# A change to a kernel

A Trainium2 kernel in Tile. Each change is traced through the code before it is run; then its result is given, and at the end why.

## The reference

~~~python
import jax, jax.numpy as jnp
from jax import lax
import numpy as np
D_MODEL = 1024
BATCH = 1
SEQ = 1024
DEPTH = 1
POOL_WIDTH = 512
POOL_WINDOWS = (2, 4, 8, 16)
N_POOL_GROUPS = len(POOL_WINDOWS)
POOL_GROUP = POOL_WIDTH // N_POOL_GROUPS
N_Q_HEADS = 8
N_KV_HEADS = 2
HEAD_DIM = 64
Q_GROUP = N_Q_HEADS // N_KV_HEADS
Q_WIDTH = N_Q_HEADS * HEAD_DIM
KV_WIDTH = N_KV_HEADS * HEAD_DIM
WINDOW = 128
BLOCK = 128
N_BRANCHES = 2
IN_WIDTH = POOL_WIDTH + Q_WIDTH + 2 * KV_WIDTH + N_BRANCHES * D_MODEL
D_FF = ((8 * D_MODEL + 3 * 256 - 1) // (3 * 256)) * 256
EPS = 1e-6
kernel_name = "hybrid_pool_swa_gated_encoder"
def rms_norm(x, gain):
    xf = x.astype(jnp.float32)
    y = xf * lax.rsqrt(jnp.mean(xf * xf, axis=-1, keepdims=True) + EPS)
    return (y * gain.astype(jnp.float32)).astype(x.dtype)
def alibi_slopes():
    h = jnp.arange(1, N_Q_HEADS + 1, dtype=jnp.float32)
    return jnp.exp2(-8.0 * h / N_Q_HEADS)
def multiscale_pool(z, w_group, scale):
    B, S, _ = z.shape
    zf = z.astype(jnp.float32)
    cs = jnp.pad(jnp.cumsum(zf, axis=1), ((0, 0), (1, 0), (0, 0)))
    t = jnp.arange(S)
    outs = []
    for g, w in enumerate(POOL_WINDOWS):
        sl = slice(g * POOL_GROUP, (g + 1) * POOL_GROUP)
        lo = jnp.clip(t - w // 2, 0, S)
        hi = jnp.clip(t + w // 2, 0, S)
        csg = cs[..., sl]
        count = (hi - lo).astype(jnp.float32)[None, :, None]
        mean = (csg[:, hi] - csg[:, lo]) / count
        outs.append(mean - zf[..., sl])
    d = jnp.stack(outs, axis=2).astype(z.dtype)
    y = jnp.einsum("bsgc,gcd->bsgd", d, w_group).reshape(B, S, POOL_WIDTH)
    return y * scale
def band_blocks(t, nb):
    B = t.shape[0]
    t = jnp.pad(t, ((0, 0), (BLOCK, BLOCK), (0, 0), (0, 0)))
    t = t.reshape(B, nb + 2, BLOCK, N_KV_HEADS, HEAD_DIM)
    return jnp.concatenate([t[:, :-2], t[:, 1:-1], t[:, 2:]], axis=2)
def windowed_gqa(q, k, v, sink):
    B, S, _ = q.shape
    nb = S // BLOCK
    qb = (q * (HEAD_DIM ** -0.5)).reshape(B, nb, BLOCK, N_KV_HEADS, Q_GROUP, HEAD_DIM)
    kb = band_blocks(k.reshape(B, S, N_KV_HEADS, HEAD_DIM), nb)
    vb = band_blocks(v.reshape(B, S, N_KV_HEADS, HEAD_DIM), nb)
    scores = jnp.einsum("bnqhgd,bnkhd->bnhgqk", qb, kb).astype(jnp.float32)
    a = jnp.arange(BLOCK)[:, None]
    c = jnp.arange(3 * BLOCK)[None, :]
    absdist = jnp.abs(a - c + BLOCK)
    kpos = (jnp.arange(nb)[:, None] - 1) * BLOCK + jnp.arange(3 * BLOCK)[None, :]
    kvalid = (kpos >= 0) & (kpos < S)
    mask = (absdist <= WINDOW)[None, :, :] & kvalid[:, None, :]
    slopes = alibi_slopes().reshape(N_KV_HEADS, Q_GROUP)[:, :, None, None]
    scores = scores - slopes * absdist.astype(jnp.float32)
    scores = jnp.where(mask[None, :, None, None, :, :], scores, -jnp.inf)
    sink_l = sink.astype(jnp.float32).reshape(N_KV_HEADS, Q_GROUP)[:, :, None, None]
    m = jnp.maximum(jnp.max(scores, axis=-1, keepdims=True), sink_l)
    p = jnp.exp(scores - m)
    denom = jnp.sum(p, axis=-1, keepdims=True) + jnp.exp(sink_l - m)
    p = (p / denom).astype(v.dtype)
    out = jnp.einsum("bnhgqk,bnkhd->bnqhgd", p, vb)
    return out.reshape(B, S, Q_WIDTH)
def setup_inputs(seed: int = 0) -> dict:
    key = jax.random.key(seed)
    ks = jax.random.split(key, 16)
    f32 = jnp.float32
    def dense(k, shape, fan_in):
        return jax.random.normal(k, shape, f32) * (fan_in ** -0.5)
    def gain(k, shape):
        return 1.0 + 0.05 * jax.random.normal(k, shape, f32)
    return {
        "x": jax.random.normal(ks[0], (BATCH, SEQ, D_MODEL), f32),
        "norm_mix": gain(ks[1], (DEPTH, D_MODEL)),
        "w_in": dense(ks[2], (DEPTH, D_MODEL, IN_WIDTH), D_MODEL),
        "w_pool_group": dense(ks[3], (DEPTH, N_POOL_GROUPS, POOL_GROUP, POOL_GROUP), POOL_GROUP),
        "pool_scale": gain(ks[4], (DEPTH, POOL_WIDTH)),
        "sink": 0.5 * jax.random.normal(ks[5], (DEPTH, N_Q_HEADS), f32),
        "w_pool_branch": dense(ks[6], (DEPTH, POOL_WIDTH, D_MODEL), POOL_WIDTH),
        "w_attn_branch": dense(ks[7], (DEPTH, Q_WIDTH, D_MODEL), Q_WIDTH),
        "w_out": dense(ks[8], (DEPTH, D_MODEL, D_MODEL), D_MODEL),
        "norm_ffn": gain(ks[9], (DEPTH, D_MODEL)),
        "w_ffn_gate": dense(ks[10], (DEPTH, D_MODEL, D_FF), D_MODEL),
        "w_ffn_up": dense(ks[11], (DEPTH, D_MODEL, D_FF), D_MODEL),
        "w_ffn_down": dense(ks[12], (DEPTH, D_FF, D_MODEL), D_FF),
        "norm_final": gain(ks[13], (D_MODEL,)),
    }
def reference(x, norm_mix, w_in, w_pool_group, pool_scale, sink, w_pool_branch,
              w_attn_branch, w_out, norm_ffn, w_ffn_gate, w_ffn_up, w_ffn_down, norm_final):
    splits = [POOL_WIDTH,
              POOL_WIDTH + Q_WIDTH,
              POOL_WIDTH + Q_WIDTH + KV_WIDTH,
              POOL_WIDTH + Q_WIDTH + 2 * KV_WIDTH,
              POOL_WIDTH + Q_WIDTH + 2 * KV_WIDTH + D_MODEL]
    h = x
    for l in range(DEPTH):
        u = rms_norm(h, norm_mix[l])
        proj = u @ w_in[l]
        z_pool, q, k, v, g_pool, g_attn = jnp.split(proj, splits, axis=-1)
        y_pool = multiscale_pool(z_pool, w_pool_group[l], pool_scale[l]) @ w_pool_branch[l]
        y_attn = windowed_gqa(q, k, v, sink[l]) @ w_attn_branch[l]
        merged = jax.nn.sigmoid(g_pool) * y_pool + jax.nn.sigmoid(g_attn) * y_attn
        h = h + merged @ w_out[l]
        u = rms_norm(h, norm_ffn[l])
        h = h + (jax.nn.silu(u @ w_ffn_gate[l]) * (u @ w_ffn_up[l])) @ w_ffn_down[l]
    return rms_norm(h, norm_final)
_drawn_inputs = setup_inputs
def setup_inputs(seed=0):
    import zlib
    import numpy as np
    out = dict(_drawn_inputs(seed))
    spreads = {}
    factors = {'sink': 8.0}
    for name, (base, spread) in spreads.items():
        noise = np.random.default_rng([zlib.crc32(name.encode()), seed]).standard_normal(out[name].shape)
        drawn = base * np.exp(spread * noise) if base else spread * noise
        out[name] = __import__('jax').numpy.asarray(drawn.astype(out[name].dtype))
    for name, factor in factors.items():
        out[name] = (out[name] * factor).astype(out[name].dtype)
    return out
~~~

## The kernel

This version passes the check below. Parts that the changes do not touch are left out, as marked.

~~~python
from contextlib import ExitStack
import concourse.bass as bass
import concourse.tile as tile
from concourse import mybir
from concourse.masks import make_identity
from concourse._compat import with_exitstack
F32 = mybir.dt.float32
F32R = mybir.dt.float32r
I32 = mybir.dt.int32
AF = mybir.ActivationFunctionType
ALU = mybir.AluOpType
P = 128
S = 1024
D = 1024
KT = D // P
NT = S // P
HALF = 512
POOL_WINDOWS = (2, 4, 8, 16)
NH = 8
HD = 64
FF = 2816
NF = FF // P
EPS = 1e-6
NEG = -3.0e38
C_Q = 512
C_K = 1024
C_V = 1152
C_G = 1280
# ... lines 29 to 35 stand in the diff
    nc = tc.nc
    x, out = x[0], out[0]
    w_in, w_out = w_in[0], w_out[0]
    w_pb, w_ab = w_pool_branch[0], w_attn_branch[0]
    w_g, w_u, w_d = w_ffn_gate[0], w_ffn_up[0], w_ffn_down[0]
    const = ctx.enter_context(tc.tile_pool(name="const", bufs=1))
    wpool = ctx.enter_context(tc.tile_pool(name="wpool", bufs=1))
    psum = ctx.enter_context(tc.tile_pool(name="psum", bufs=8, space=bass.MemoryType.PSUM))
    dram = ctx.enter_context(tc.tile_pool(name="dram", bufs=1, space=bass.MemoryType.DRAM))
    h_dram = dram.tile([S, D], F32, name="h_dram")
    g_dram = dram.tile([2 * D, S], F32, name="g_dram")
    act_dram = dram.tile([SPILL * P, S], F32, name="act_dram")
    q_dram = dram.tile([2 * P, S], F32, name="q_dram")
    a_dram = dram.tile([512, S], F32, name="a_dram")
    p_dram = dram.tile([512, S], F32, name="p_dram")
# ... lines 51 to 54 left out
    def split(src, hi, lo, scale=None, eng=None):
        if scale is None:
            ins = nc.scalar.copy(out=hi, in_=src)
            (eng or nc.vector).tensor_tensor(out=lo, in0=src, in1=as32(hi), op=ALU.subtract)
        else:
            ins = nc.scalar.activation(out=hi, in_=src, func=AF.Copy, scale=scale)
            nc.vector.scalar_tensor_tensor(out=lo, in0=src, scalar=scale, in1=as32(hi),
                                           op0=ALU.mult, op1=ALU.subtract)
# ... lines 63 to 71 left out
    def split_chunk(src, eng=None):
        hi = wpool.tile([P, 512], F32R, tag="whi", bufs=4, name="whi")
        lo = wpool.tile([P, 512], F32R, tag="wlo", bufs=4, name="wlo")
        if len(src.shape) == 3:
            split(src, hi.rearrange("p (k c) -> p k c", c=P), lo.rearrange("p (k c) -> p k c", c=P), eng=eng)
        else:
            split(src, hi, lo, eng=eng)
        return hi, lo
    def ahead(n):
        for _ in range(n):
            if len(ready) < len(specs):
                ready.append(specs[len(ready)]())
    def weights():
        i = state["used"]
        if i == len(ready):
            ahead(1)
        state["used"] = i + 1
        got, ready[i] = ready[i], None
        return got
    ORDER = ("P1", "P2", "P5", "P6", "P7", "P3", "P4")
    A_OF = {"P1": "A11", "P2": "A12", "P3": "S4", "P4": "A22", "P5": "S1", "P6": "S2", "P7": "S3"}
    BANK = {"P1": "Z", "P2": "Z", "P5": "X", "P3": "X", "P7": "Y", "P4": "Y", "P6": "W"}
    blocks = {}
    def block_weights(w, c0, unit, prod, kind, eng):
        if (prod == "P2" and kind != "whole") or (prod == "P1" and kind == "early"):
            return split_chunk(load_cols(w, 0 if prod == "P1" else 4, c0, P), eng)
        if prod == ("P5" if kind == "early" else "P1"):
            both = [load_cols(w, 4 * i, c0) for i in range(2)]
            blocks[unit] = [[both[i][:, :, s * P:(s + 1) * P] for s in range(2)] for i in range(2)]
# ... lines 101 to 104 left out
        if prod == "P1":
            return split_chunk(b11)
        if prod == "P2":
            return split_chunk(b21)
        if prod == "P5":
            return split_chunk(less(b11, b12, b11))
        if prod == "P6":
            return split_chunk(less(b11, b22, b11))
        if prod == "P7":
            return split_chunk(less(b12, b22, b12))
        if prod == "P3":
            return split_chunk(b22)
        return split_chunk(less(b21, b21, b11))
    def queue_products(sequence, columns, kinds, eng_of=lambda unit: None):
        for unit, prod in sequence:
            specs.append(lambda unit=unit, prod=prod: block_weights(
                *columns(unit), unit, prod, kinds.get(unit, "whole"), eng_of(unit)))
    psb, sb = {}, {}
    def product(unit, prod, combos, tile_of, dest, result, cols=slice(0, HALF), w=None):
        wh, wl = w or weights()
        key = (unit, BANK[prod])
        opening = prod not in ("P2", "P3", "P4")
        if opening and key not in psb:
            psb[key] = bank(BANK[prod])
        ps = psb[key][:, cols]
        hi, lo = combos[A_OF[prod]]
        for k in range(4):
            c = slice(k * P, (k + 1) * P)
            for i, (wt, at) in enumerate(((wh, hi), (wh, lo), (wl, hi))):
                nc.tensor.matmul(ps, wt[:, c], at[:, k, cols], start=opening and k == 0 and i == 0,
                                 stop=k == 3 and i == 2, skip_group_check=not opening)
        add = dict(op=ALU.add)
# ... lines 137 to 140 left out
        elif prod == "P2":
            if cols.stop == HALF:
                result(unit, 0, 0, psb[key])
        elif prod == "P5":
            sb[unit, "s5"] = tile_of("s5", unit)
            nc.scalar.copy(out=sb[unit, "s5"], in_=ps)
        elif prod == "P6":
            nc.vector.tensor_tensor(out=sb[unit, "s1"], in0=ps, in1=sb[unit, "s1"], **add)
        elif prod == "P7":
            t = tile_of("t3", unit)
            nc.vector.tensor_tensor(out=t, in0=ps, in1=sb[unit, "s1"], **add)
            out = dest(unit, 1, 1) or t
            nc.gpsimd.tensor_tensor(out=out, in0=t, in1=sb[unit, "s5"], **add)
            result(unit, 1, 1, out)
        elif prod == "P3":
            out = dest(unit, 0, 1) or sb[unit, "s5"]
            nc.vector.tensor_tensor(out=out, in0=ps, in1=sb[unit, "s1"], **add)
            result(unit, 0, 1, out)
        else:
            out = dest(unit, 1, 0) or sb[unit, "s1"]
            nc.vector.tensor_tensor(out=out, in0=ps, in1=sb[unit, "s1"], **add)
            result(unit, 1, 0, out)
    def mm3(ps, wh, wl, xh, xl, first, last):
        nc.tensor.matmul(ps, wh, xh, start=first, stop=False)
        nc.tensor.matmul(ps, wh, xl, start=False, stop=False)
        nc.tensor.matmul(ps, wl, xh, start=False, stop=last)
    warm = const.tile([P, 1], F32, name="warm")
# ... lines 168 to 171 left out
    gain = const.tile([P, D], F32, name="gain_mix", tag="gain", bufs=1)
# ... lines 173 to 190 left out
    def half_of(half):
        return slice(half * HALF, (half + 1) * HALF)
# ... lines 193 to 206 left out
    big = tc.alloc_tile_pool(name="big", bufs=2, side="right")
    u_rest = tc.alloc_tile_pool(name="u_rest", bufs=1, side="right")
    combos = {}
    a1 = [big.tile([P, 8, HALF], F32R, tag="big", name="a1") for _ in range(2)]
    for i, name in enumerate(("A11", "A12")):
        combos[name] = tuple(t[:, 4 * i:4 * i + 4] for t in a1)
    for name in ("S1", "S2", "S3", "S4", "A22"):
        combos[name] = tuple(u_rest.tile([P, 4, HALF], F32R, name="%s_%s" % (name, p)) for p in ("hi", "lo"))
    st = tc.alloc_tile_pool(name="st", bufs=1, side="right")
    later = []
    def in_tile(tag, unit):
        pool = const if tag == "c11" else st if tag == "s1" else later[0]
        return pool.tile([P, HALF], F32, tag=tag, bufs={"s1": 4, "c11": 1}.get(tag, 2), name=tag)
    zt, qq, kkh, kkl = {}, {}, {}, {}
    vv = {}
    def in_dest(unit, row, col):
        if unit in ("z01", "z23"):
            g = 2 * (unit == "z23") + col
            return zt[g][:, PAD + row * HALF:PAD + (row + 1) * HALF]
        return None
    def in_result(unit, row, col, src):
        sl = half_of(row)
        if unit[0] == "g":
            j = 2 * unit[1] + col
            out = in_tile("c11", unit) if (row, col) == (0, 0) else src
            nc.scalar.activation(out=out, in_=src, func=AF.Sigmoid)
            nc.sync.dma_start(out=g_dram[j * P:(j + 1) * P, sl], in_=out)
        elif unit in ("z01", "z23"):
            if (row, col) == (0, 0):
                nc.scalar.copy(out=in_dest(unit, 0, 0), in_=src)
        elif unit == "q23":
            out = src
            if (row, col) == (0, 0):
                out = in_tile("c11", unit)
                nc.scalar.copy(out=out, in_=src)
            nc.gpsimd.dma_start(out=q_dram[col * P:(col + 1) * P, sl], in_=out)
        elif unit == "q01":
            use_q(col, sl, src)
        elif col == 0:
            use_k(sl, src)
        else:
            use_v(row, src)
    def use_k(sl, src):
        for g in range(2):
            own = slice(g * HD, (g + 1) * HD)
            other = slice((1 - g) * HD, (2 - g) * HD)
            nc.scalar.copy(out=kkh[g][own, sl], in_=src[own])
            nc.scalar.copy(out=kkh[g][other, sl], in_=src[own])
            for o in (own, other):
                nc.vector.tensor_tensor(out=kkl[g][o, sl], in0=src[own], in1=as32(kkh[g][own, sl]), op=ALU.subtract)
    def use_v(row, src):
        ps = bank("vtp")
        for i in range(4):
            nc.tensor.transpose(out=ps[:, i * P:(i + 1) * P], in_=src[:, i * P:(i + 1) * P], identity=ident)
# ... lines 261 to 263 left out
    def use_q(j, sl, src):
        for i in range(2):
            own = slice(i * HD, (i + 1) * HD)
            other = slice((1 - i) * HD, (2 - i) * HD)
            q = qq[2 * j + i]
            nc.scalar.activation(out=q[own, sl], in_=src[own], func=AF.Copy, scale=HD ** -0.5)
            nc.vector.scalar_tensor_tensor(out=q[other, sl], in0=src[own], scalar=HD ** -0.5,
                                           in1=as32(q[own, sl]), op0=ALU.mult, op1=ALU.subtract)
    def in_product(unit, prod, **kw):
        product(unit, prod, combos, in_tile, in_dest, in_result, **kw)
    xin = tc.alloc_tile_pool(name="xin", bufs=1)
    xts = []
    def load_x(t):
        xt = xin.tile([P, D], F32, tag="xt", bufs=3, name="xt")
        for cs in ((half_of(0), half_of(1)) if t == 0 else (slice(0, D),)):
            nc.sync.dma_start(out=xt[:, cs], in_=x[t * P:(t + 1) * P, cs])
        if t == 0:
            nc.sync.dma_start(out=gain, in_=norm_mix[0:1, :].partition_broadcast(P))
        xts.append(xt)
    u_first = []
    def block_columns(t, u):
        ts = slice((t % 4) * P, (t % 4 + 1) * P)
        def to(name, src):
            ps = bank("tp")
            for k in range(4):
                nc.tensor.transpose(out=ps[:, k * P:(k + 1) * P], in_=src[:, k * P:(k + 1) * P], identity=ident)
            hi, lo = combos[name]
            split(ps.rearrange("p (k c) -> p k c", c=P), hi[:, :, ts], lo[:, :, ts])
        if t < 4:
            to("A11", u[:, half_of(0)])
            to("A12", u[:, half_of(1)])
            u_first.append(u)
            return
        u1, u2 = u[:, half_of(0)], u[:, half_of(1)]
        f1, f2 = u_first[t - 4][:, half_of(0)], u_first[t - 4][:, half_of(1)]
# ... lines 299 to 301 left out
        s = xin.tile([P, HALF], F32, tag="s", bufs=2, name="s")
        to("S1", combine(s, u1, u2, ALU.add))
# ... lines 304 to 311 left out
    for t in range(NT):
        xt = xts[t]
        junk = xin.tile([P, D], F32, tag="junk", bufs=1, name="junk")
        ssq = xin.tile([P, 1], F32, tag="ssq", bufs=2, name="ssq")
        if t == 0:
            sq2 = xin.tile([P, 2], F32, name="sq2")
            for i in range(2):
                nc.scalar.activation(out=junk[:, half_of(i)], in_=xt[:, half_of(i)], func=AF.Square,
                                     accum_out=sq2[:, i:i + 1])
            nc.vector.tensor_tensor(out=ssq, in0=sq2[:, 0:1], in1=sq2[:, 1:2], op=ALU.add)
# ... lines 322 to 324 left out
        ut = xin.tile([P, D], F32, tag="ut", bufs=6, name="ut")
        for cs in ((half_of(0), half_of(1)) if t == 0 else (slice(0, D),)):
            nc.vector.scalar_tensor_tensor(out=ut[:, cs], in0=xt[:, cs], scalar=rstd, in1=gain[:, cs],
                                           op0=ALU.mult, op1=ALU.mult)
# ... lines 329 to 331 left out
        if t == 0:
            ahead(2)
            load_x(2)
            ahead(2)
            load_x(3)
        if t == 1:
            w_first = [weights() for _ in range(4)]
        if t in (1, 3):
            for i in range(4):
                in_product(*sequence[i], cols=slice((t - 1) * P, (t + 1) * P), w=w_first[i])
            if t == 3:
                ahead(3)
        if t >= 4:
            in_product(*sequence[t])
# ... lines 346 to 351 stand in the diff
    nc.vector.tensor_scalar(out=nsink, in0=sink_b, scalar1=-1.0, scalar2=None, op0=ALU.mult)
    wg_raw = zp.tile([P, 4, P], F32, name="wg_raw")
    nc.sync.dma_start(out=wg_raw, in_=w_pool_group[0].rearrange("g c d -> c g d"))
    wg_hi = zp.tile([P, 4, P], F32R, name="wg_hi")
    wg_lo = zp.tile([P, 4, P], F32R, name="wg_lo")
    split(wg_raw, wg_hi, wg_lo)
    edge_n = zp.tile([P, 4, 2, PAD], F32, name="edge_n")
    edge_i = zp.tile([P, 4, 2, PAD], I32, name="edge_i")
    nc.gpsimd.memset(edge_i, 1)
    for g, w in enumerate(POOL_WINDOWS):
        nc.gpsimd.iota(edge_i[:, g, 0, :w // 2], pattern=[[1, w // 2]], base=w // 2, channel_multiplier=0)
        if w > 2:
            nc.gpsimd.iota(edge_i[:, g, 1, :w // 2 - 1], pattern=[[-1, w // 2 - 1]], base=w - 1,
                           channel_multiplier=0)
    nc.vector.tensor_copy(out=edge_n, in_=edge_i)
    nc.vector.reciprocal(out=edge_n, in_=edge_n)
    def z_tile(g):
        zt[g] = z = zp.tile([P, S + 2 * PAD], F32, tag="z", bufs=3, name="z")
        nc.gpsimd.memset(z[:, :PAD], 0.0)
        nc.gpsimd.memset(z[:, PAD + S:], 0.0)
    def windows(g):
        win, z = POOL_WINDOWS[g], zt[g]
        cur, span, length = z, 1, S + 2 * PAD
# ... lines 375 to 383 stand in the diff
        for e, t0, n in ends:
            nc.vector.tensor_tensor(out=edge[:, e, :n], in0=cur[:, lo + t0:lo + t0 + n],
# ... lines 386 to 391 stand in the diff
        for e, t0, n in ends:
# ... lines 393 to 400 stand in the diff
            p = zp.tile([P, HALF], F32, tag="p", bufs=2, name="p")
# ... lines 402 to 414 stand in the diff
            for g in range(2):
                kkh[g] = att.tile([P, S], F32R, tag="kkh", bufs=2, name="kkh")
                kkl[g] = att.tile([P, S], F32R, tag="kkl", bufs=2, name="kkl")
            for h in range(4):
# ... lines 419 to 427 stand in the diff
            u_rest.release()
    def queue_maps(w):
        for j in range(0, KT, 2):
            box = {}
# ... lines 432 to 465 stand in the diff
        nc.sync.dma_start(out=raw, in_=q_dram[h * P:(h + 1) * P, :])
        for i in range(2):
            qq[4 + 2 * h + i] = (att2 if h == 0 else att).tile([P, S], F32R, tag="qq", bufs=2 if h == 0 else 4,
                                                             name="qq")
# ... lines 470 to 485 stand in the diff
        return bias
    def scores(g, n, bias):
        j0, j1 = max(0, n - 1), min(NT - 1, n + 1)
# ... lines 489 to 496 stand in the diff
            nc.tensor.matmul(ps[:, :W], q, kkh[g][:, keys], start=True, stop=False)
            nc.tensor.matmul(ps[:, :W], q, kkl[g][:, keys], start=False, stop=True)
# ... lines 499 to 509 stand in the diff
        nc.scalar.activation(out=se, in_=se, func=AF.Exp)
# ... lines 511 to 521 stand in the diff
        pt = []
        for jj in range(nj):
            ps = bank("pt")
            for i in range(4):
                nc.tensor.transpose(out=ps[:, i * P:(i + 1) * P], in_=s[:, i, jj * P:(jj + 1) * P],
                                    identity=ident)
            hi = sm.tile([P, 512], F32R, tag="pth", bufs=3, name="pth")
            lo = sm.tile([P, 512], F32R, tag="ptl", bufs=3, name="ptl")
            split(ps, hi, lo)
            pt.append((hi, lo))
        return pt
    def values(unit, pt):
        g, n, j0, nj, s = unit
        ps = bank("pv")
        for jj in range(nj):
# ... lines 537 to 601 stand in the diff
        raw = raw_tile()
        nc.sync.dma_start(out=raw, in_=w_out[k * P:(k + 1) * P, :])
        split(raw, *wo[k])
    gain2 = const.tile([P, D], F32, tag="gain", bufs=1, name="gain_ffn")
    nc.scalar.dma_start(out=gain2, in_=norm_ffn[0:1, :].partition_broadcast(P))
    def split_merged(t, parts=1):
        mh = wo_a.tile([P, KT, P], F32R, tag="mh", bufs=2, name="mh")
        ml = wo_a.tile([P, KT, P], F32R, tag="ml", bufs=2, name="ml")
        for i in range(parts):
# ... lines 611 to 629 stand in the diff
        xt = op.tile([P, D], F32, tag="xt", bufs=2, name="xt2")
        nc.sync.dma_start(out=xt, in_=x[t * P:(t + 1) * P, :])
        return xt
    def finish(u2, t):
        ts = slice((t % 4) * P, (t % 4 + 1) * P)
        def emit(b, pv):
            nc.scalar.copy(out=merged[t // 4][:, 4 * b:4 * b + 4, ts], in_=pv)
            if t < 4:
                hi, lo = combos["A1%d" % (b + 1)]
                split(pv, hi[:, :, ts], lo[:, :, ts])
        transposed(u2, emit)
    xt = load_x2(0)
    for k in range(WO_A, KT):
        prep_wo(k)
    pend = None
    for t in range(NT):
# ... lines 646 to 649 left out
        ps = [bank("wo0"), bank("wo1")]
        for k in range(KT):
            wh, wl = wo[k]
            for i, (mt, wt) in enumerate(((mh, wh), (mh, wl), (ml, wh))):
                for n in range(2):
                    nc.tensor.matmul(ps[n], mt[:, k], wt[:, half_of(n)],
                                     start=k == 0 and i == 0, stop=k == KT - 1 and i == 2)
        for n in range(2):
            nc.vector.tensor_tensor(out=hx[:, half_of(n)], in0=ps[n], in1=hx[:, half_of(n)], op=ALU.add)
        nc.gpsimd.dma_start(out=h_dram[t * P:(t + 1) * P, :], in_=hx)
        u2 = op.tile([P, D], F32, tag="u2", bufs=2, name="u2")
# ... lines 661 to 663 left out
        nc.vector.scalar_tensor_tensor(out=u2, in0=hx, scalar=rstd, in1=gain2, op0=ALU.mult, op1=ALU.mult)
        if pend is not None:
# ... lines 666 to 669 left out
    f_kinds = {("f",) + u: "early" for u in FU[:2 * EARLY]}
# ... lines 671 to 675 left out
    ahead(3)
    def u_block(name):
        for k in range(4):
            hi, lo = (t[:, k] for t in combos[name])
            a11, a12, a21, a22 = (merged[r][:, 4 * i + k] for r in range(2) for i in range(2))
            s = a22
            if name == "S1":
                nc.vector.tensor_tensor(out=s, in0=a21, in1=s, op=ALU.add)
# ... lines 684 to 690 left out
            split(s, hi, lo)
    DN_ORDER = ("P1", "P5", "P2", "P7", "P6", "P4", "P3")
# ... lines 693 to 695 left out
    def load_down(i, c, k, prod):
# ... lines 697 to 699 left out
        nc.sync.dma_start(out=raws[i, c, prod, k][:, :n],
                          in_=w_d[f * P:(f + n) * P, half_of(c)].rearrange("(f p) c -> p f c", p=P))
# ... lines 702 to 705 left out
    def down_operands(prod, k):
        (a11, a21), (a12, a22) = [[acts[ROWS[i][k]][:, half_of(r)] for r in range(2)] for i in range(2)]
# ... lines 708 to 710 left out
        elif prod == "P5":
            a = dn_pool[0].tile([P, HALF], F32, tag="s1", bufs=2, name="dn_s1")
            nc.vector.tensor_tensor(out=a, in0=a21, in1=a22, op=ALU.add)
# ... lines 714 to 717 left out
        elif prod == "P7":
# ... lines 719 to 722 left out
        elif prod == "P6":
            a, b = a21, a11
            nc.vector.tensor_tensor(out=a, in0=a22, in1=a, op=sub)
            nc.gpsimd.tensor_tensor(out=b, in0=b, in1=down_weights(0, 0, k, prod), op=ALU.add)
        elif prod == "P4":
# ... lines 728 to 732 left out
        if prod == "P1" and k < 2:
            return split_chunk(b) + split_chunk(a)
        ah = dn_pool[0].tile([P, HALF], F32R, tag="ah", bufs=4, name="ah")
        al = dn_pool[0].tile([P, HALF], F32R, tag="al", bufs=4, name="al")
        ins = split(a, ah, al)
        if prod == "P5" and 2 <= k < 2 + NT:
            with tc.issue_after(ins):
                nc.scalar.dma_start(out=o[k - 2], in_=h_dram[(k - 2) * P:(k - 1) * P, :])
        return split_chunk(b) + (ah, al)
    for prod in DN_ORDER:
        for k in range(NK):
            down.append(lambda prod=prod, k=k: down_operands(prod, k))
    kept = {}
    sig = {}
    early_tiles = {tag: early.tile([P, HALF], F32, name=tag) for tag in ("s1g", "s1u")}
    late_pools = []
    def ff_tile(tag, unit):
        if tag == "c11":
            return in_tile(tag, unit)
        tag += "gu"[unit[1]]
        if not late_pools:
            return early_tiles[tag]
        return late_pools[1].tile([P, HALF], F32, tag=tag, bufs=1 if tag[-1] == "u" else 2, name=tag)
    def open_late():
# ... lines 757 to 763 stand in the diff
    def ff_result(unit, row, col, src):
        m_, j = unit[1:]
        f = 2 * j + col
        if m_ == 0:
            out = ff_tile("c11", unit) if (row, col) == (0, 0) else src
            nc.scalar.activation(out=out, in_=src, func=AF.Silu)
            sig[j, row, col] = out
            return
        g = sig.pop((j, row, col))
        if f >= SPILL:
            i = (f - SPILL) // 4
            if i not in kept:
                kept[i] = big.tile([P, 4, S], F32, tag="big", name="act")
            nc.vector.tensor_tensor(out=kept[i][:, (f - SPILL) % 4, half_of(row)], in0=src, in1=g, op=ALU.mult)
        else:
            nc.vector.tensor_tensor(out=g, in0=src, in1=g, op=ALU.mult)
            nc.gpsimd.dma_start(out=act_dram[f * P:(f + 1) * P, half_of(row)], in_=g)
    made = set(("A11", "A12"))
    for unit, prod in f_seq:
# ... lines 783 to 788 left out
        if name not in made:
            u_block(name)
            made.add(name)
        product(unit, prod, combos, ff_tile, lambda *_: None, ff_result)
        ahead(1)
        if len(ready) == len(specs) and not raws:
            acts.update({SPILL + f: kept[f // 4][:, f % 4] for f in range(NF - SPILL)})
            for k in range(0, 8, 2):
                load_down(0, 0, k, "P1")
# ... lines 798 to 806 stand in the diff
        nc.sync.dma_start(out=t, in_=act_dram[f * P:(f + 2) * P, :].rearrange("(f p) q -> p f q", p=P))
        acts[f], acts[f + 1] = t[:, 0], t[:, 1]
        if f == 10:
            load_down(0, 0, 8, "P1")
            load_down(0, 0, 10, "P1")
    gain3 = const.tile([P, D], F32, tag="gain", bufs=1, name="gain_fin")
    nc.scalar.dma_start(out=gain3, in_=norm_final.rearrange("(o d) -> o d", o=1).partition_broadcast(P))
    dn = tc.alloc_tile_pool(name="dn", bufs=1)
    dn_pool.append(dn)
    specs += down[1:]
    ahead(2)
    o += [dn.tile([P, D], F32, tag="o", bufs=NT, name="o") for _ in range(NT)]
    ssq = dn.tile([P, 2, NT], F32, name="ssq3")
    def add_to(t, c, src, eng=None):
        (eng or nc.vector).tensor_tensor(out=o[t][:, half_of(c)], in0=src, in1=o[t][:, half_of(c)], op=ALU.add)
    def square(t, c):
        junk = dn.tile([P, HALF], F32, tag="junk", bufs=1, name="junk3")
        nc.scalar.activation(out=junk, in_=o[t][:, half_of(c)], func=AF.Square, accum_out=ssq[:, c, t:t + 1])
    def last_norm(t):
        tot = dn.tile([P, 1], F32, tag="tot", bufs=2, name="tot")
        nc.vector.tensor_tensor(out=tot, in0=ssq[:, 0, t:t + 1], in1=ssq[:, 1, t:t + 1], op=ALU.add)
        rstd = rstd_of(tot, dn)
        nc.scalar.activation(out=o[t][:, :HALF], in_=o[t][:, :HALF], func=AF.Copy, scale=rstd)
        nc.sync.dma_start(out=out[t * P:(t + 1) * P, :HALF], in_=o[t][:, :HALF])
        cs = half_of(1)
        nc.vector.scalar_tensor_tensor(out=o[t][:, cs], in0=o[t][:, cs], scalar=rstd, in1=gain3[:, cs],
                                       op0=ALU.mult, op1=ALU.mult)
        nc.gpsimd.dma_start(out=out[t * P:(t + 1) * P, cs], in_=o[t][:, cs])
    def use_gain(t):
        nc.gpsimd.tensor_tensor(out=o[t][:, :HALF], in0=o[t][:, :HALF], in1=gain3[:, :HALF], op=ALU.mult)
    s1 = [dn.tile([P, HALF], F32, name="p1_%d" % t) for t in range(4)]
    groups = {}
    def done(prod, t, ps):
        if prod == "P1":
            nc.scalar.copy(out=s1[t], in_=ps)
        elif prod == "P5":
# ... lines 843 to 848 left out
        elif prod == "P7":
            add_to(4 + t, 1, ps)
        elif prod == "P6":
            nc.vector.tensor_tensor(out=s1[t], in0=ps, in1=s1[t], op=ALU.add)
# ... lines 853 to 856 left out
        elif prod == "P4":
# ... lines 858 to 865 left out
    for prod in DN_ORDER:
        if prod == "P2":
            ps = groups["P1"]
        elif prod == "P4":
            ps = groups["P7"]
# ... lines 871 to 873 left out
        opening = prod not in ("P2", "P4")
        def accumulate(k, t, got):
            wh, wl, ah, al = got
            ts = slice(t * P, (t + 1) * P)
            for e, (at, wt) in enumerate(((ah, wh), (ah, wl), (al, wh))):
# ... lines 879 to 881 left out
        for k in range(NK - late):
            got = weights()
            for t in range(4):
                accumulate(k, t, got)
            ahead(1)
        tail = [weights() for _ in range(late)]
# ... lines 888 to 892 left out
        ahead(1)
# ... lines 894 to 896 left out
    dn.release()
    spilled.release()
    big.release()
_INS = ["x", "norm_mix", "w_in", "w_pool_group", "pool_scale", "sink", "w_pool_branch", "w_attn_branch", "w_out",
        "norm_ffn", "w_ffn_gate", "w_ffn_up", "w_ffn_down", "norm_final"]
_OUTS = [((1, S, D), "float32")]
def kernel(**inputs):
    import numpy as _np
    import concourse.bacc as _bacc
    import concourse.tile as _tile
    from concourse import mybir as _mybir
    from concourse.bass_utils import run_bass_kernel_spmd as _run
    nc = _bacc.Bacc("TRN2", target_bir_lowering=False, num_devices=1)
    arrays, args = {}, []
    for name in _INS:
        a = _np.ascontiguousarray(inputs[name])
        arrays[f"in_{name}_dram"] = a
        args.append(nc.dram_tensor(f"in_{name}_dram", a.shape, _mybir.dt.from_np(a.dtype), kind="ExternalInput").ap())
# ... lines 915 to 921 stand in the diff
    return got[0]
~~~

## The check

Each version is built for the chip and then run in the instruction-level simulator with its race detector on. The run must end, and the outputs must be finite and agree with the reference within bounds. A version can fail by a data race, a semaphore race, a deadlock, NaN or inf, wrong values, a read of memory that it has not written, or a refusal by the build. The simulator fills memory that was never written with NaN and refuses most reads of bytes that still belong to an earlier tile. Tile gives a tile its slot at its first write; tiles of one tag take their slots in the order in which the code first writes them, while other ready work may be reordered; a deadlock over slots is found when the kernel is built.

## Change 1, to the kernel above

~~~diff
--- before.py
+++ after.py
@@ -29,7 +29,11 @@
 PAD = 8
 SPILL = 14
 TAIL = 4
-POOL_STEPS = 13
+STEPS = (0, 0, 1, 1, 1, 1, 1, 1, 1, 1, 2, 2, 1, 1, 2, 2, 2, 2, 2)
+LAG = 2
+P_AT = 1
+BIAS_AT = 5
+POOL_HEADS = (2, 3)
 @with_exitstack
 def encoder_kernel(ctx, tc, x, norm_mix, w_in, w_pool_group, pool_scale, sink, w_pool_branch,
                    w_attn_branch, w_out, norm_ffn, w_ffn_gate, w_ffn_up, w_ffn_down, norm_final, out):
@@ -346,6 +350,14 @@
             ahead(1)
     xin.release()
     later.append(tc.alloc_tile_pool(name="st2", bufs=1, side="right"))
+    both = const.tile([P, D], F32, tag="gain", bufs=1, name="dist")
+    dist, far = both[:, :3 * P], both[:, 3 * P:6 * P]
+    dist_i = far.bitcast(I32)
+    nc.gpsimd.iota(dist_i, pattern=[[-1, 3 * P]], base=P, channel_multiplier=1)
+    nc.vector.tensor_copy(out=dist, in_=dist_i)
+    nc.vector.tensor_scalar(out=far, in0=dist, scalar1=-1.0, scalar2=None, op0=ALU.mult)
+    nc.vector.tensor_tensor(out=dist, in0=dist, in1=far, op=ALU.max)
+    nc.vector.tensor_scalar(out=far, in0=dist, scalar1=float(P), scalar2=NEG, op0=ALU.is_gt, op1=ALU.mult)
     zp = tc.alloc_tile_pool(name="zp", bufs=1)
     nc.sync.dma_start(out=sink_b, in_=sink[0:1, :].partition_broadcast(P))
     nc.sync.dma_start(out=psc, in_=pool_scale.rearrange("o (g p) -> p (o g)", p=P))
@@ -375,9 +387,10 @@
         while span < win:
             length -= span
             nxt = zp.tile([P, S + 2 * PAD], F32, tag="zs", bufs=2, name="zs")
-            nc.gpsimd.tensor_tensor(out=nxt[:, :length], in0=cur[:, :length], in1=cur[:, span:span + length],
+            nc.vector.tensor_tensor(out=nxt[:, :length], in0=cur[:, :length], in1=cur[:, span:span + length],
                                     op=ALU.add)
             cur, span = nxt, 2 * span
+            yield
         lo = PAD - win // 2
         ends = [(0, 0, win // 2)] + ([(1, S - win // 2 + 1, win // 2 - 1)] if win > 2 else [])
         edge = zp.tile([P, 2, PAD], F32, tag="edge", bufs=2, name="edge")
@@ -386,6 +399,7 @@
                                     in1=edge_n[:, g, e, :n], op=ALU.mult)
             nc.vector.tensor_tensor(out=edge[:, e, :n], in0=edge[:, e, :n],
                                     in1=z[:, PAD + t0:PAD + t0 + n], op=ALU.subtract)
+        yield
         d = cur[:, lo:lo + S]
         nc.vector.scalar_tensor_tensor(out=d, in0=d, scalar=1.0 / win, in1=z[:, PAD:PAD + S],
                                        op0=ALU.mult, op1=ALU.subtract)
@@ -393,8 +407,10 @@
             nc.vector.tensor_copy(out=d[:, t0:t0 + n], in_=edge[:, e, :n])
         d_hi = zp.tile([P, S], F32R, tag="d_hi", bufs=1, name="d_hi")
         d_lo = zp.tile([P, S], F32R, tag="d_lo", bufs=1, name="d_lo")
+        yield
         split(d, d_hi, d_lo)
         for half in range(2):
+            yield
             sl = half_of(half)
             ps = bank("gm")
             mm3(ps, wg_hi[:, g], wg_lo[:, g], d_hi[:, sl], d_lo[:, sl], True, True)
@@ -402,13 +418,19 @@
             nc.scalar.activation(out=p, in_=ps, func=AF.Copy, scale=psc[:, g:g + 1])
             nc.gpsimd.dma_start(out=p_dram[g * P:(g + 1) * P, sl], in_=p)
     att = None
+    jobs = []
     for i, (unit, prod) in enumerate(sequence):
         if i < NT:
             continue
         if prod == "P1" and unit in ("z01", "z23"):
             z_tile(2 * (unit == "z23"))
             z_tile(2 * (unit == "z23") + 1)
+        if jobs and next(jobs[0], "end") == "end":
+            jobs.pop(0)
         if prod == "P1" and unit == "kv":
+            for job in jobs:
+                for _ in job:
+                    pass
             zp.release()
             att = tc.alloc_tile_pool(name="att", bufs=1)
             vv[0] = att.tile([P, NT, 2, 2, HD], F32R, name="vv")
@@ -419,9 +441,9 @@
                 qq[h] = att.tile([P, S], F32R, tag="qq", bufs=4, name="qq")
         in_product(unit, prod)
         ahead(1)
-        for g, after in enumerate((("z01", "P4"), ("z23", "P5"), ("z23", "P4"), (("g", 4), "P7"))):
+        for g, after in enumerate((("z01", "P4"), ("z01", "P4"), ("z23", "P4"), ("z23", "P4"))):
             if (unit, prod) == after:
-                windows(g)
+                jobs.append(windows(g))
         if (unit, prod) == sequence[-len(deferred) - 1]:
             later[0].release()
             st.release()
@@ -432,34 +454,33 @@
             def chunk(j, s, box=box):
                 if s == 0:
                     box["r"] = load_cols(w, 0, j * P)
-                return split_chunk(box["r"][:, :, s * P:(s + 1) * P], nc.gpsimd if w is w_pb else None)
+                return split_chunk(box["r"][:, :, s * P:(s + 1) * P], nc.gpsimd)
             for s in range(2):
                 specs.append(lambda j=j, s=s, chunk=chunk: chunk(j, s))
     queue_maps(w_pb)
-    queue_maps(w_ab)
+    for _ in range(2):
+        queue_maps(w_ab)
     pp = tc.alloc_tile_pool(name="pp", bufs=1, side="right")
     merged = []
     def halves(pool, names):
         return [pool.tile([P, 4, S], F32R, name=n) for n in names]
-    def load_branch(src, hi, lo):
-        for h in range(2):
+    def load_branch(src, hi, lo, halves_=(0, 1)):
+        for h in halves_:
             for t in (0, 2):
                 raw = raw_tile().rearrange("p (t q) -> p t q", t=2)
                 nc.sync.dma_start(out=raw, in_=src[t * P:(t + 2) * P, half_of(h)].rearrange("(t p) q -> p t q", p=P))
                 split(raw, hi[:, t:t + 2, half_of(h)], lo[:, t:t + 2, half_of(h)])
-    def load_gate(pool, j):
-        gt = pool.tile([P, S], F32, tag="sg", bufs=2, name="sg")
-        nc.sync.dma_start(out=gt, in_=g_dram[j * P:(j + 1) * P, :])
+    def load_gate(pool, j, half):
+        gt = pool.tile([P, HALF], F32, tag="sg", bufs=4, name="sg")
+        nc.sync.dma_start(out=gt, in_=g_dram[j * P:(j + 1) * P, half_of(half)])
         return gt
-    def branch(j, half, w, hi, lo, gt):
-        sl = half_of(half)
+    def branch(w, hi, lo, sl):
         ps = bank("br")
         for k in range(4):
             c = slice(k * P, (k + 1) * P)
             mm3(ps, w[0][:, c], w[1][:, c], hi[:, k, sl], lo[:, k, sl], k == 0, k == 3)
         return ps
     p_hi, p_lo = halves(pp, ("p_hi", "p_lo"))
-    load_branch(p_dram, p_hi, p_lo)
     att2 = tc.alloc_tile_pool(name="att2", bufs=1)
     def load_q(h):
         raw = raw_tile()
@@ -470,16 +491,8 @@
         for half in range(2):
             use_q(2 + h, half_of(half), raw[:, half_of(half)])
     sm = tc.alloc_tile_pool(name="sm", bufs=1)
-    dist_i = sm.tile([P, 3 * P], I32, name="dist_i")
-    nc.gpsimd.iota(dist_i, pattern=[[-1, 3 * P]], base=P, channel_multiplier=1)
-    dist = sm.tile([P, 3 * P], F32, name="dist")
-    nc.vector.tensor_copy(out=dist, in_=dist_i)
-    far = sm.tile([P, 3 * P], F32, name="far")
-    nc.vector.tensor_scalar(out=far, in0=dist, scalar1=-1.0, scalar2=None, op0=ALU.mult)
-    nc.vector.tensor_tensor(out=dist, in0=dist, in1=far, op=ALU.max)
-    nc.vector.tensor_scalar(out=far, in0=dist, scalar1=float(P), scalar2=NEG, op0=ALU.is_gt, op1=ALU.mult)
     def bias_of(g):
-        bias = sm.tile([P, 4, 3 * P], F32, tag="bias", bufs=1, name="bias")
+        bias = sm.tile([P, 4, 3 * P], F32, tag="bias", bufs=2, name="bias")
         for i in range(4):
             nc.vector.scalar_tensor_tensor(out=bias[:, i], in0=dist, scalar=-(2.0 ** -(4 * g + i + 1)), in1=far,
                                            op0=ALU.mult, op1=ALU.add)
@@ -489,8 +502,8 @@
         nj = j1 - j0 + 1
         W, c0 = nj * P, (j0 - n + 1) * P
         keys = slice(j0 * P, j0 * P + W)
-        s = sm.tile([P, 4, 3 * P], F32, tag="s", bufs=2, name="s")
-        mx = sm.tile([P, 4], F32, tag="mx", bufs=2, name="mx")
+        s = sm.tile([P, 4, 3 * P], F32, tag="s", bufs=3, name="s")
+        mx = sm.tile([P, 4], F32, tag="mx", bufs=3, name="mx")
         for i in range(4):
             ps = bank("sc")
             q = qq[4 * g + i][:, n * P:(n + 1) * P]
@@ -499,11 +512,11 @@
             nc.vector.tensor_tensor_reduce(out=s[:, i, :W], in0=ps[:, :W], in1=bias[:, i, c0:c0 + W], scale=1.0,
                                            scalar=NEG, op0=ALU.add, op1=ALU.max, accum_out=mx[:, i:i + 1])
         hs = slice(4 * g, 4 * g + 4)
-        negm = sm.tile([P, 4], F32, tag="negm", bufs=2, name="negm")
+        negm = sm.tile([P, 4], F32, tag="negm", bufs=3, name="negm")
         nc.vector.scalar_tensor_tensor(out=negm, in0=mx, scalar=-1.0, in1=nsink[:, hs], op0=ALU.mult, op1=ALU.min)
-        se = sm.tile([P, 4], F32, tag="se", bufs=2, name="se")
+        se = sm.tile([P, 4], F32, tag="se", bufs=3, name="se")
         nc.vector.tensor_tensor(out=se, in0=negm, in1=sink_b[:, hs], op=ALU.add)
-        den = sm.tile([P, 4], F32, tag="den", bufs=2, name="den")
+        den = sm.tile([P, 4], F32, tag="den", bufs=3, name="den")
         for i in range(4):
             nc.scalar.activation(out=s[:, i, :W], in_=s[:, i, :W], func=AF.Exp, bias=negm[:, i:i + 1],
                                  accum_out=den[:, i:i + 1])
@@ -511,11 +524,8 @@
         nc.vector.tensor_tensor(out=den, in0=den, in1=se, op=ALU.add)
         nc.vector.reciprocal(out=den, in_=den)
         for i in range(4):
-            if i == 1:
-                nc.scalar.activation(out=s[:, i, :W], in_=s[:, i, :W], func=AF.Copy, scale=den[:, i:i + 1])
-            else:
-                (nc.gpsimd if i > 1 else nc.vector).tensor_scalar(
-                    out=s[:, i, :W], in0=s[:, i, :W], scalar1=den[:, i:i + 1], scalar2=None, op0=ALU.mult)
+            (nc.gpsimd if i in POOL_HEADS else nc.vector).tensor_scalar(
+                out=s[:, i, :W], in0=s[:, i, :W], scalar1=den[:, i:i + 1], scalar2=None, op0=ALU.mult)
         return g, n, j0, nj, s
     def probs(unit):
         g, n, j0, nj, s = unit
@@ -537,65 +547,74 @@
             v = vv[0][:, j0 + jj, g].rearrange("p a d -> p (a d)")
             nc.tensor.matmul(ps, v, pt[jj][0], start=jj == 0, stop=False)
             nc.tensor.matmul(ps, v, pt[jj][1], start=False, stop=jj == nj - 1)
-        low = sm.tile([HD, 512], F32, tag="low", bufs=1, name="low")
+        low = in_tile("c11", None)[:HD]
         nc.scalar.copy(out=low, in_=ps[HD:])
         at = sm.tile([P, 2, P], F32, tag="at", bufs=2, name="at")
         a = ps[:HD].rearrange("p (t b q) -> p t b q", t=2, b=2)
         b = low.rearrange("p (t b q) -> p t b q", t=2, b=2)
         for o in range(2):
             nc.vector.tensor_tensor(out=at[o * HD:(o + 1) * HD], in0=a[:, :, o], in1=b[:, :, o], op=ALU.add)
-        nc.gpsimd.dma_start(
+        nc.sync.dma_start(
             out=a_dram[2 * g * P:(2 * g + 2) * P, n * P:(n + 1) * P].rearrange("(t p) q -> p t q", p=P), in_=at)
     units = [(g, n) for g in range(2) for n in range(NT)]
-    pool_steps = [(j, half) for j in range(KT) for half in range(2)]
-    pb, pg = {}, {}
-    def pool_step():
-        if not pool_steps:
-            return
-        j, half = pool_steps.pop(0)
-        if half == 0:
-            pb[j], pg[j] = weights(), load_gate(pp, j)
-        if not merged:
-            merged.extend(big.tile([P, KT, HALF], F32, tag="big", name="merged") for _ in range(2))
-        ps = branch(j, half, pb[j], p_hi, p_lo, pg[j])
-        nc.vector.tensor_tensor(out=merged[half][:, j], in0=ps, in1=pg[j][:, half_of(half)], op=ALU.mult)
-        if half == 1:
+    pool_steps = [(0, j, half) for j in range(KT) for half in range(2)]
+    pool_steps += [(1, j, half) for half in range(2) for j in range(KT)]
+    held, brs = {}, []
+    def branch_step():
+        b, j, half = pool_steps.pop(0)
+        sl = half_of(half)
+        if b == 0:
+            if half == 0:
+                held["w"] = weights()
+            pool, hi, lo = pp, p_hi, p_lo
+            if not merged:
+                merged.extend(big.tile([P, KT, HALF], F32, tag="big", name="merged") for _ in range(2))
+        else:
+            if not brs:
+                pp.release()
+                brs.append(tc.alloc_tile_pool(name="br", bufs=1, side="right"))
+                brs.extend(halves(brs[0], ("a_hi", "a_lo")))
+            if j == 0:
+                load_branch(a_dram, *brs[1:], (half,))
+            held["w"] = weights()
+            pool, hi, lo = brs
+        gt = load_gate(pool, b * KT + j, half)
+        ps = branch(held["w"], hi, lo, sl)
+        if b == 0:
+            nc.vector.tensor_tensor(out=merged[half][:, j], in0=ps, in1=gt, op=ALU.mult)
+        else:
+            nc.vector.tensor_tensor(out=gt, in0=ps, in1=gt, op=ALU.mult)
+            nc.gpsimd.tensor_tensor(out=merged[half][:, j], in0=merged[half][:, j], in1=gt, op=ALU.add)
+        if b == 1 or half == 1:
             ahead(1)
-    scored, valued, bias = [], [], None
-    for i in range(len(units) + 2):
-        if valued:
+    scored, valued, biases = [], [], []
+    for i in range(len(units) + LAG):
+        if i == P_AT:
+            load_branch(p_dram, p_hi, p_lo)
+        if len(scored) > LAG or (scored and i >= len(units)):
+            u = scored.pop(0)
+            valued.append((u, probs(u)))
+        if len(valued) > 1 or (valued and i >= len(units)):
             values(*valued.pop(0))
+        for _ in range(STEPS[i]):
+            branch_step()
         if i < len(units):
             g, n = units[i]
-            if n == 0:
-                bias = bias_of(g)
-                if g == 0:
-                    load_q(0)
-                else:
-                    load_q(1)
-            scored.append(scores(g, n, bias))
-        if (i + 1) * POOL_STEPS // len(units) > i * POOL_STEPS // len(units) or i >= len(units):
-            pool_step()
-        if len(scored) > 1 or i >= len(units):
-            if scored:
-                u = scored.pop(0)
-                valued.append((u, probs(u)))
+            if i in (0, BIAS_AT):
+                biases.append(bias_of(len(biases)))
+            if i in (4, 8):
+                load_q(i // 4 - 1)
+            scored.append(scores(g, n, biases[g]))
     while valued:
         values(*valued.pop(0))
     sm.release()
     att2.release()
     att.release()
-    br = tc.alloc_tile_pool(name="br", bufs=1)
-    a_hi, a_lo = halves(br, ("a_hi", "a_lo"))
-    load_branch(a_dram, a_hi, a_lo)
-    while pool_steps:
-        pool_step()
-    pp.release()
-    first = tc.alloc_tile_pool(name="first", bufs=1, side="right")
+    first = tc.alloc_tile_pool(name="first", bufs=1)
     combos = {}
     for name in ("A11", "A12"):
         combos[name] = tuple(first.tile([P, 4, HALF], F32R, name="%s_%s" % (name, s)) for s in ("hi", "lo"))
-    wo_a = tc.alloc_tile_pool(name="wo_a", bufs=1, side="right")
+    wo_a = tc.alloc_tile_pool(name="wo_a", bufs=1)
     WO_A = 2
     wo = [tuple(wo_a.tile([P, D], F32R, name="wo%d_%s" % (k, s)) for s in ("hi", "lo")) for k in range(WO_A)]
     def prep_wo(k):
@@ -611,19 +630,13 @@
             ks = slice(i * KT // parts, (i + 1) * KT // parts)
             split(merged[t // 4][:, ks, (t % 4) * P:(t % 4 + 1) * P], mh[:, ks], ml[:, ks])
         return mh, ml
-    for j in range(KT):
-        wa, gt = weights(), load_gate(br, KT + j)
-        for half in range(2):
-            sl = half_of(half)
-            ps = branch(j, half, wa, a_hi, a_lo, gt)
-            nc.vector.tensor_tensor(out=gt[:, sl], in0=ps, in1=gt[:, sl], op=ALU.mult)
-            nc.gpsimd.tensor_tensor(out=merged[half][:, j], in0=merged[half][:, j], in1=gt[:, sl], op=ALU.add)
-        ahead(1)
-        if j >= KT - WO_A:
-            prep_wo(j - KT + WO_A)
+    while pool_steps:
+        if len(pool_steps) in (4, 2):
+            prep_wo(2 - len(pool_steps) // 2)
+        branch_step()
     m = split_merged(0, 2)
-    br.release()
-    early = tc.alloc_tile_pool(name="early", bufs=1)
+    brs[0].release()
+    early = tc.alloc_tile_pool(name="early", bufs=1, side="right")
     op = tc.alloc_tile_pool(name="op", bufs=1)
     wo += [tuple(op.tile([P, D], F32R, name="wo%d_%s" % (k, s)) for s in ("hi", "lo")) for k in range(WO_A, KT)]
     def load_x2(t):
@@ -757,7 +770,7 @@
         finish(*pend)
         op.release()
         wo_a.release()
-        second = tc.alloc_tile_pool(name="second", bufs=1, side="right")
+        second = tc.alloc_tile_pool(name="second", bufs=1)
         for name in ("S1", "S2", "S3", "S4", "A22"):
             combos[name] = tuple(second.tile([P, 4, HALF], F32R, name="%s_%s" % (name, s)) for s in ("hi", "lo"))
         late_pools.extend((second, tc.alloc_tile_pool(name="ff", bufs=1)))
@@ -798,9 +811,9 @@
         if (unit, prod) == f_seq[-1]:
             specs.append(down[0])
     late_pools[1].release()
-    early.release()
     late_pools[0].release()
     first.release()
+    early.release()
     spilled = tc.alloc_tile_pool(name="spilled", bufs=1, side="right")
     for f in [12, 10] + list(range(0, 10, 2)):
         t = spilled.tile([P, 2, S], F32, name="act%d" % f)
@@ -915,7 +928,7 @@
     for i, (shape, dtype) in enumerate(_OUTS):
         dt = _mybir.dt.from_np(_np.dtype(dtype))
         args.append(nc.dram_tensor(f"out_{i}_dram", shape, dt, kind="ExternalOutput").ap())
-    with _tile.TileContext(nc) as tc:
+    with _tile.TileContext(nc, schedule_with_timeline_sim=True) as tc:
         encoder_kernel(tc, *args)
     r = _run(nc, [arrays], core_ids=[0])
     got = tuple(r.results[0][f"out_{i}_dram"] for i in range(len(_OUTS)))
~~~

### Trace

1. The diff, hunk by hunk.
 - Constants: `POOL_STEPS` gives way to `STEPS` (19 entries), `LAG = 2`, `P_AT`, `BIAS_AT`, `POOL_HEADS`.
 - `dist`/`far` move from `sm` into a const tile of tag "gain", bufs 1.
 - `windows` becomes a generator. Its adds go to VectorE, and a `jobs` list is advanced one step per product and drained before `zp.release()`.
 - `queue_maps(w_ab)` runs twice, with chunk splits on GpSimd.
 - `load_branch` takes halves; `load_gate` loads [P, 512] with bufs 4.
 - `sm`: "bias" 2, "s" 3, small tags 3; "low" becomes `c11`.
 - The attention loop is reordered with `LAG`; attention branch steps join the pool steps.
 - `br` and `early` move right; `first`, `wo_a` and `second` move left, with releases reordered.
 - `TileContext` gets `schedule_with_timeline_sim=True`.

2. `dist` under tag "gain". The last traced read of the first gain is the `ut` line at t = 7, before `both` is allocated. `iota` writes `far.bitcast(I32)`, 384 words, before `tensor_copy` reads them; `far` is overwritten afterwards. `both` is 1024 columns and the views use 0..767. `gain2`, the next tile of the tag, is written after the last `bias_of` in the code. Every byte read is written first, so this closes.

3. `windows` as a generator. Does a z tile wait for a reader that waits on it? Tag "z" has 3 slots: z0, z1, z2, then z3 needs z0 back. `z_tile(3)` is traced at P1 of z23. z0's readers come from `windows(0)`, queued after ("z01", "P4"). For win = 2 the first three calls of `next` cover the add, the edges, and the `d` line that last reads z0. Those use VectorE and touch nothing in z3. z3 is first needed as a destination by P7, the (1, 1) result. No cycle is visible. The drain before `zp.release()` finishes every job, so all four 128-row parts of `p_dram` are written. Closed on the printed lines.

4. Weight count. Pool steps use 8 chunks (one per j, held over two halves), attention steps 16 (one per step). Specs: 8 from `queue_maps(w_pb)` and 2 × 8 from `w_ab`. `if b == 1 or half == 1: ahead(1)` fires 8 + 16 = 24 times. The order matches too: pool j ascending, then j ascending for each half. Counts agree.

5. New operands. `in_tile("c11", None)[:HD]` is 64 × 512 F32 and tag c11 selects `const`, so `later[0]` is not touched. GpSimd now splits weight chunks whose source, hi and lo are all in SBUF; the Trainium skill's PSUM page bars GpSimd only from PSUM. The branch's `ps` is read by VectorE, and GpSimd's merged add has only SBUF operands. Legal.

6. Space and pool order. `sm` gains 6 KiB of bias and 6 KiB of "s", and loses 4.5 KiB of dist, far and dist_i plus 2 KiB of low. The total cannot be formed from what is printed. On the right, `pp` is released before `br` opens, and `br` before `early`; both sit above `big`. On the left, `first`, `wo_a`, `op` are followed by release of `op`, then `wo_a`, then `second` and `ff`; the final releases keep stack order. Nothing refused here.

7. The attention loop by hand. `range(len(units) + LAG)` gives i = 0..17. Pop and `probs` come first, then `values`, then branch steps, then `scores` appends.
 - i = 0: nothing popped, append 0. i = 1: list [0], append 1. i = 2: length 2, and `len(scored) > LAG` is false; append, giving [0, 1, 2].
 - i = 3: length 3, pop 0; append 3. i = 4: pop 1; `valued` holds 2, so `values` of unit 0.
 - In general at iteration i, unit i − 3 is popped and unit i − 4 is valued; after it the list holds i − 2, i − 1, i.

8. Does the first attention step read `a_dram` in time? Cumulative `STEPS`: 8 after i = 9, then 10, 12, 13, 14, and 16 after i = 14. The first b = 1 step is at i = 15 and calls `load_branch(a_dram, ..., (0,))`. Columns 0..511 need n = 0..3 for both g, that is units 0..3 and 8..11. At i = 15 unit 11 is valued before the branch steps. This is exactly enough, and Tile orders the DRAM tile's write and read. Closed.

9. The end of the loop. After i = 15 the list is [13, 14, 15], `valued` is [12].
 - i = 16: `scored and i >= len(units)` pops 13; `valued` [12, 13], so values of 12, leaving [13].
 - i = 17: pops 14; `valued` [13, 14], values of 13, leaving [14].
 - The loop ends with `scored` = [15].
 The following code is `while valued: values(*valued.pop(0))`, which handles 14 only. Nothing printed pops `scored` again before `sm.release()`. `STEPS` has 19 entries, i = 0..18, while the loop uses 18, so entry 18 is never reached.

10. What unit 15 should have written. It is (g, n) = (1, 7). `values` is the only printed writer of `a_dram`, with rows `2 * g * P:(2 * g + 2) * P` = 256..511 and columns 896..1023. No other unit covers that rectangle, so it stays unwritten.

11. Who reads it? The loop ran 22 branch steps; 10 remain: half 0 j = 6, 7 and half 1 j = 0..7. `while pool_steps` runs them after `sm`, `att2` and `att` are released. At half 1, j = 0, `load_branch(a_dram, *brs[1:], (1,))` loads columns 512..1023; its t = 2 trip reads rows 256..511. That includes the missing 256 × 128 block. The tile has overlapping writers for n = 4..6, so the build has an allocated tile and dependencies to track; the block itself still carries the never-written fill, NaN.

12. Where the NaN goes. Unless a check stops it first, the load puts it in `raw`; `split` copies it into `a_hi`, and `a_lo` becomes NaN minus NaN. `mm3` contracts k = 2, 3 over it, so output columns 896..1023 of the branch would be NaN. `gt` would be NaN and the add would carry it to `merged[1]`, then to `wo`, `h_dram` and output rows 896..1023.

13. Remaining place: `prep_wo` at `len(pool_steps) in (4, 2)` gives indices 0 and 1, as `WO_A = 2` needs. Fine.

14. Weighing. The missing unit is certain on every schedule, since it is fixed by the Python loop. No race, cycle or illegal operand was found to come earlier. The root is a read of a DRAM block that was never written. The simulator fills such memory with NaN and is said to refuse most reads of bytes of an earlier tile, which these are not, so the failure is expected to show as NaN during the run, in the second-half attention branch. A report worded as an unwritten read is the nearest alternative.

Verdict before the run: it produces NaN or inf (chance of passing: 3 in 100).

### Result

The version produced NaN or inf.

~~~text
NonfiniteError: a_dram_70 has 32768 nan elements, 25%
~~~

## Trying a fix

Step 9 found it: unit 15 is never popped. Step 10's block, 256 × 128, is the message's 32768 elements of `a_dram_70`; 25% is its share of the 256 × 512 load in step 11. The loop needs one more pass, matching the 19 entries of `STEPS`.

~~~diff
--- before.py
+++ after.py
@@ -589,5 +589,5 @@
             ahead(1)
     scored, valued, biases = [], [], []
-    for i in range(len(units) + LAG):
+    for i in range(len(units) + LAG + 1):
         if i == P_AT:
             load_branch(p_dram, p_hi, p_lo)
~~~

At i = 18 unit 15 is popped and unit 14 valued; `while valued` then writes unit 15's block. `STEPS[18]` is 2, so 24 branch steps run inside, leaving exactly the eight of half 1, traced after all of `a_dram` is written. `prep_wo` still meets 4 and 2. Slots see the same pattern as before. The remaining risk is a fault past the NaN, which ended the earlier run, or a changed schedule. Chance of passing: 88 in 100.

The patched version passed the check.

The run confirms that one more trip of the attention loop lets the whole program end with finite, agreeing outputs; the patched version was not run on a chip. The patch cures the fault: unit 15, which was already scored at i = 15, is now also turned into probabilities and stored. It gives up no part of the change and uses the last entry of `STEPS`. The printed code shows no second loop with this slip. No hunk of the change was tested alone.

## Why change 1 failed

The rule is code arithmetic: a delayed loop that pops one unit a trip, with nothing after it to empty the list, needs one drain trip for each unit still waiting when the trip of the last append ends. Popping before the append under `len(scored) > LAG` leaves `LAG` + 1 units waiting, so `LAG` drain trips are one short.

Before the change, `scores` appended first and `len(scored) > 1` popped afterwards. One unit was left waiting when the trip of the last append ended, and the first of the two extra trips of `range(len(units) + 2)` popped it.

The NaN comes from the checker's fill of memory never written. A chip would also be harmed: that attention block is never stored, so the branch uses whatever HBM holds (not run).

The trace in hindsight. Step 9 decided it, and steps 10 and 11 correctly named the block and the load that reads it.

Step 3 is false in "z3 is first needed as a destination by P7": `z_tile(3)` at P1 of z23 already writes z3 with `nc.gpsimd.memset(z[:, :PAD], 0.0)`. The patched version keeps that code.

Step 12 is incomplete in ending at "output rows 896..1023": S1 adds a21 to the same columns of a22, and P5, made from S1, shares bank X with P3, whose result is (0, 1), so NaN would also reach rows 384..511 (not run).

Steps 3 and 6 rested partly on left-out lines; the patched version builds and passes with those pools and jobs, which settles both doubts for the check.

To carry over. When a software pipeline's lag, or the order of its append and its pop, changes, run the loop's last trips by hand: the units still waiting when the trip of the last append ends must all be popped by the drain trips or by a loop after them, or the last units are never stored.
